# A change to a kernel

A Trainium2 kernel in raw Bass. Each change is traced through the code before it is run; then its result is given, and at the end why.

## The inputs

From the reference program:

~~~python
D_MODEL = 1024
BATCH = 1
SEQ = 512
DEPTH = 2
CHUNK = 64
MEM_LEN = 256
HEAD_DIM = 64
EPS = 1e-6
X_HEADS = 4
X_WIDTH = X_HEADS * HEAD_DIM
TOK_WIDTH = D_MODEL - X_WIDTH
GMLP_BLOCK = 128
A_GROUPS = 4
A_GC = TOK_WIDTH // A_GROUPS
B_HEADS = TOK_WIDTH // HEAD_DIM
B_KV_HEADS = 3
B_GROUP = B_HEADS // B_KV_HEADS
KV_WIDTH = B_KV_HEADS * HEAD_DIM
WINDOW = 128
WINDOW_CHUNKS = WINDOW // CHUNK
ROPE_THETA = 500000.0
ROPE_DIM = HEAD_DIM // 4
D_FF = 4 * D_MODEL
N_A = (DEPTH + 1) // 2
N_B = DEPTH // 2
kernel_name = "hybrid_gmlp_swa_sink_memxattn_trunk"
_drawn_inputs = setup_inputs
def setup_inputs(seed: int = 0) -> dict:
    key = jax.random.key(seed)
    ks = jax.random.split(key, 24)
    f32 = jnp.float32
    nrm = lambda k, shape, scale: jax.random.normal(k, shape, f32) * scale
    gain = lambda k, shape: 1.0 + 0.02 * jax.random.normal(k, shape, f32)
    x = jax.random.normal(ks[0], (BATCH, SEQ, D_MODEL), f32)
    mem = jax.random.normal(ks[1], (BATCH, MEM_LEN, D_MODEL), f32)
    offset = jax.random.randint(ks[2], (BATCH, 1), 0, 64) * CHUNK
    positions = (offset + jnp.arange(SEQ, dtype=jnp.int32)[None, :]).astype(jnp.int32)
    return {
        "x": x,
        "mem": mem,
        "positions": positions,
        "ln_mix": gain(ks[3], (DEPTH, D_MODEL)),
        "ln_mem": gain(ks[4], (DEPTH, D_MODEL)),
        "w_mem_kv": nrm(ks[5], (DEPTH, D_MODEL, 2 * X_WIDTH), D_MODEL ** -0.5),
        "xq_norm": gain(ks[6], (DEPTH, HEAD_DIM)),
        "xk_norm": gain(ks[7], (DEPTH, HEAD_DIM)),
        "ln_mlp": gain(ks[8], (DEPTH, D_MODEL)),
        "w_up": nrm(ks[9], (DEPTH, D_MODEL, D_FF), D_MODEL ** -0.5),
        "w_down": nrm(ks[10], (DEPTH, D_FF, D_MODEL), D_FF ** -0.5),
        "a_w_in": nrm(ks[11], (N_A, D_MODEL, 2 * TOK_WIDTH + X_WIDTH), D_MODEL ** -0.5),
        "a_ln_g": gain(ks[12], (N_A, TOK_WIDTH)),
        "a_ln_b": nrm(ks[13], (N_A, TOK_WIDTH), 0.02),
        "a_w_s": nrm(ks[14], (N_A, A_GROUPS, GMLP_BLOCK, GMLP_BLOCK), 0.5 * GMLP_BLOCK ** -0.5),
        "a_b_s": gain(ks[15], (N_A, A_GROUPS, GMLP_BLOCK)),
        "a_w_out": nrm(ks[16], (N_A, TOK_WIDTH + X_WIDTH, D_MODEL), D_MODEL ** -0.5),
        "b_w_in": nrm(ks[17], (N_B, D_MODEL, TOK_WIDTH + 2 * KV_WIDTH + X_WIDTH), D_MODEL ** -0.5),
        "b_q_norm": gain(ks[18], (N_B, HEAD_DIM)),
        "b_k_norm": gain(ks[19], (N_B, HEAD_DIM)),
        "b_sinks": nrm(ks[20], (N_B, B_HEADS), 0.5),
        "b_w_out": nrm(ks[21], (N_B, TOK_WIDTH + X_WIDTH, D_MODEL), D_MODEL ** -0.5),
    }
def setup_inputs(seed=0):
    import zlib
    import numpy as np
    out = dict(_drawn_inputs(seed))
    spreads = {}
    factors = {'ln_mix': 4.149,
     'ln_mem': 8.0,
     'xq_norm': 8.0,
     'xk_norm': 8.0,
     'a_ln_g': 8.0,
     'a_ln_b': 8.0,
     'a_b_s': 5.319,
     'b_q_norm': 8.0,
     'b_k_norm': 8.0,
     'b_sinks': 8.0}
    for name, (base, spread) in spreads.items():
        noise = np.random.default_rng([zlib.crc32(name.encode()), seed]).standard_normal(out[name].shape)
        drawn = base * np.exp(spread * noise) if base else spread * noise
        out[name] = __import__('jax').numpy.asarray(drawn.astype(out[name].dtype))
    for name, factor in factors.items():
        out[name] = (out[name] * factor).astype(out[name].dtype)
    return out
~~~

## The kernel

This version passes the check below. Parts that the changes do not touch are left out, as marked.

~~~python
from contextlib import ExitStack
import numpy as np
import concourse.bass as bass
from concourse import mybir
F32 = mybir.dt.float32
F32R = mybir.dt.float32r
I32 = mybir.dt.int32
ALU = mybir.AluOpType
ACT = mybir.ActivationFunctionType
AX = mybir.AxisListType.X
P = 128
D = 1024
SEQ = 512
DEPTH = 2
MEM = 256
HD = 64
XH = 4
XW = XH * HD
TOK = D - XW
GROUPS = 4
GC = TOK // GROUPS
HEADS = TOK // HD
KVH = 3
CHUNK = 64
DFF = 4 * D
ROPE_DIM = HD // 4
ROPE_THETA = 500000.0
EPS = 1e-6
QK_SCALE = HD ** -0.5
KT = D // P
TT = SEQ // P
MT = MEM // P
TOKT = TOK // P
QUARTERS = DFF // D
SLOTS = 4
SWA_UNITS = KVH * TT
CROSS_UNITS = 2 * XH
SPATIAL_LAG = 3
H_MEMK = [0, 2]
H_MEMV = [4, 6]
H_L0 = 8
H_XQ = [H_L0, H_L0 + 2 + 2 * TOKT + KT + 2 * QUARTERS * KT]
H_V0 = H_XQ[0] + 2
H_U0 = H_V0 + TOKT
H_OUT0 = H_U0 + TOKT
H_MLP0 = H_OUT0 + KT
H_V1 = H_XQ[1] + 2
H_K1 = H_V1 + 2
H_Q1 = H_K1 + KVH
H_OUT1 = H_Q1 + TOKT
H_MLP1 = H_OUT1 + KT
H_OUT = [H_OUT0, H_OUT1]
H_MLP = [H_MLP0, H_MLP1]
HALVES = H_MLP1 + 2 * QUARTERS * KT
PAIRS = (HALVES + 1) // 2
assert H_XQ[1] == H_MLP0 + 2 * QUARTERS * KT and HALVES == 179
assert H_V1 % SLOTS <= SLOTS - 2 and all(h % 2 == 0 for h in (*H_MEMV, H_V0))
def plan_turns():
    order, used = [], {}
    def turn(name, *halves):
        for h in halves:
            used[h] = len(order)
        order.append(name)
    turn("MK0", 0, 1)
    turn("MK1", 2, 3)
    turn("MV0", 4, 5)
    turn("MS")
# ... lines 68 to 76 stand in the diff
            if (c, t) == (0, 0):
                turn("XS0")
                turn("RB0")
    for i in range(TOKT):
        turn(f"U{i}", H_U0 + i)
        if i >= SPATIAL_LAG:
            turn(f"SV{i - SPATIAL_LAG}")
    for i in range(TOKT - SPATIAL_LAG, TOKT):
        turn(f"SV{i}")
    for layer in range(DEPTH):
        if layer == 1:
            turn("XQ1_0", H_XQ[1])
            turn("XQ1_1", H_XQ[1] + 1)
            turn("NS2")
            for t in range(TT):
                turn(f"V1_{t}", *((H_V1, H_V1 + 1) if t == TT - 1 else ()))
                if t == 0:
                    turn("XS1")
            for g in range(KVH):
                turn(f"K{g}", H_K1 + g)
            turn("Q0", H_Q1)
            turn("KS")
            for i in range(1, TOKT):
                turn(f"Q{i}", H_Q1 + i)
                if i <= KVH:
                    turn(f"KB{i - 1}")
                if i % 2:
                    turn(f"QS{i // 2}")
            for w in range(SWA_UNITS):
                turn(f"SA{w}")
                turn(f"SB{w}")
        for d in range(KT):
            turn(f"OUT{layer}_{d}", H_OUT[layer] + d)
        h = H_MLP[layer]
        for t in range(KT):
            turn(f"UP{layer}_0_{t}", h + t)
            if t == 1:
                turn(f"NS{1 + 2 * layer}")
        h += KT
        for q in range(QUARTERS):
            for t in range(KT):
                turn(f"DN{layer}_{q}_{t}", h)
                h += 1
            if q < QUARTERS - 1:
                for t in range(KT):
                    turn(f"UP{layer}_{q + 1}_{t}", h)
                    h += 1
    return {n: i for i, n in enumerate(order)}, used
TURN, USED_UP = plan_turns()
# ... lines 126 to 149 left out
def build(nc, xT, memT, pos, W, cols_d, tabs_d, ln_d, bsx_d, wsT_d, out):
    with ExitStack() as ctx:
# ... lines 152 to 162 left out
        w_raw = sb("w_raw", [P, SLOTS, KT * P])
        w_hi = sb("w_hi", [P, KT, SLOTS * P], F32R)
        w_lo = sb("w_lo", [P, KT, SLOTS * P], F32R)
# ... lines 166 to 186 left out
        def carve(n, begin=None):
            if begin is not None:
                at[0] = begin
# ... lines 190 to 196 left out
        u0 = carve(TOKT * SEQ).rearrange("p (i t) -> p i t", i=TOKT)
        ln_gb = carve(2 * TOK).rearrange("p (s c) -> p s c", s=2)
        bsx = carve(TOKT * P).rearrange("p (i t) -> p i t", i=TOKT)
# ... lines 200 to 202 left out
        q1 = carve(TOKT * SEQ).rearrange("p (i t) -> p i t", i=TOKT)
        k1 = carve(KVH * SEQ).rearrange("p (i t) -> p i t", i=KVH)
        v1 = [carve(TT * KVH * HD).rearrange("p (t c) -> p t c", t=TT) for _ in range(2)]
        rot_s = carve(2 * SEQ).rearrange("p (b t) -> p b t", b=2)
        swapped = [rot_s[:, 0, :], rot_s[:, 1, :], x_sq[:, 0, :], x_sq[:, 1, :]]
        k_sq = carve(KVH * SEQ).rearrange("p (b t) -> p b t", b=KVH)
        ang, turns_n, far_t, pos_f = (q1[:, i, :] for i in range(4))
# ... lines 210 to 216 left out
        n_root = cols_of(TT)
# ... lines 218 to 234 left out
        ks_a = cols_of(TT * KVH)
        ks_b = cols_of(TT * KVH)
        ks_r = cols_of(TT * KVH)
# ... lines 238 to 256 left out
        first_loaded = [sem(f"first_loaded{i}") for i in range(SLOTS)]
# ... lines 258 to 272 left out
        pT_act, pT_dve = sem("pT_act"), sem("pT_dve")
        hid_hi_done, hid_done = sem("hid_hi_done"), sem("hid_done")
        v0_gelu, ln_stats, v0_normed, v0_done = (sem(n) for n in ("v0_gelu", "ln_stats", "v0_normed", "v0_done"))
        u_done, gated_done = sem("u_done"), sem("gated_done")
        sin_arg, trig_done = sem("sin_arg"), sem("trig_done")
        swap_zeroed, rot_cos, rotated = sem("swap_zeroed"), sem("rot_cos"), sem("rotated")
        swap_in = [sem(f"swap_in{i}") for i in range(4)]
        hid_squared, x_updated = sem("hid_squared"), sem("x_updated")
        dve_step = sem("dve_step")
        block = ctx.enter_context(nc.Block())
        HID_L = KT + QUARTERS * KT
        X_L = QUARTERS * KT
        ROOT = {n: i + 1 for i, n in enumerate(["xs0", "ln", "xs1", "ks", "qs"])}
        DIAG_TURN = {"n0": "RB0", "kb0": "KB0", "kb1": "KB1", "kb2": "KB2"}
        DIAG = {n: i + 1 for i, n in enumerate(DIAG_TURN)}
        def bank(t):
            return t % ACC
        def acc_of(name):
            return acc[:, bank(TURN[name]), :]
        def release(ins, name):
            ins.then_inc(acc_free[bank(TURN[name])], 1)
        def wait_read(eng, name):
            eng.wait_ge(acc_free[bank(TURN[name])], TURN[name] // ACC + 1)
        def slot(h, n=1):
            s = h % SLOTS
            return slice(s * P, (s + n) * P)
        @block.sync
        def _(sp):
            def load(pair, free, sems):
                sp.wait_ge(w_ready, free)
                sp.dma_start(w_raw[:, 2 * sems:2 * sems + 2, :].rearrange("p s n -> p (s n)"),
                             W[bass.ds(pair, 1), :, :].rearrange("o p n -> p (o n)")
                             if not isinstance(pair, int) else W[pair, :, :]).then_inc(w_loaded[sems], 16)
            def first(h):
                sp.dma_start(w_raw[:, h, :], W[h // 2, :, (h % 2) * KT * P:(h % 2 + 1) * KT * P]).then_inc(
                    first_loaded[h], 16)
            def load_mem(i):
                sp.dma_start(mem_in[:, 2 * i:2 * i + 2, :], memT[:, 2 * i:2 * i + 2, :]).then_inc(mem_loaded[i], 16)
            n = KT * P // 2
            sp.dma_start(w_raw[:, 0, 0:n], W[0, :, 0:n]).then_inc(part_loaded, 16)
            sp.dma_start(cols[:], cols_d).then_inc(cols_in, 16)
            load_mem(0)
            sp.dma_start(w_raw[:, 0, n:2 * n], W[0, :, n:2 * n]).then_inc(first_loaded[0], 16)
            first(1)
            for i in range(1, 4):
                load_mem(i)
            first(2)
            first(3)
            load(2, 2, 0)
# ... lines 322 to 331 stand in the diff
            sp.wait_ge(stored, 16 * KT)
        @block.gpsimd
        def _(pool):
            pool.memset(ones[:], 1.0).then_inc(ones_set, 1)
            pool.memset(eps_share[:], EPS * HD / D).then_inc(eps_set, 1)
            def split(h, done):
                pool.wait_ge(w_hi_done, done)
                o = w_lo[:, :, slot(h)]
                pool.tensor_tensor(o, w_raw[:, h % SLOTS, :].rearrange("p (k n) -> p k n", k=KT),
                                   w_hi[:, :, slot(h)].bitcast(F32), ALU.subtract).then_inc(w_ready, 1)
            def splits(a, b):
                for h in range(a, b):
                    split(h, h + 1)
            def add_square(n, k):
                c = KT * n + k
                pool.wait_ge(x_squared, c + 1)
                if k == 0:
                    pool.wait_ge(turn_done, TURN[f"NS{n - 1}"] + 1)
                    pool.tensor_copy(sq_sum[:], x_sq[:, 0, :]).then_inc(sq_added, 1)
                else:
                    pool.wait_ge(sq_added, c)
                    pool.tensor_tensor(sq_sum[:], sq_sum[:], x_sq[:, k % 2, :], ALU.add).then_inc(sq_added, 1)
            def mlp(layer):
                h0 = H_MLP[layer]
                ahead = SLOTS
                splits(h0 + ahead, h0 + KT + ahead)
                body = h0 + KT + ahead
                with pool.Fori(0, QUARTERS - 1) as q:
                    for j in range(2 * KT):
                        split(body + j, q * (2 * KT) + (body + j + 1))
            def mlp_end(layer):
                body = H_MLP[layer] + KT + SLOTS + 2 * KT * (QUARTERS - 1)
                for t in range(KT):
                    if body + t < HALVES:
                        split(body + t, body + t + 1)
                    if layer < DEPTH - 1 and t >= 1:
                        add_square(2 * (layer + 1), t - 1)
                if layer < DEPTH - 1:
                    add_square(2 * (layer + 1), KT - 1)
            pool.wait_ge(w_ready, 1)
            splits(1, H_U0 + SLOTS + 1)
            for t in range(TT - 1):
                pool.wait_ge(v0_normed, t + 1)
                pool.tensor_tensor(v0[:, t, :], v0[:, t, :], ln_gb[:, 1, :], ALU.add).then_inc(v0_done, 1)
            def gate(i):
                wait_read(pool, f"SV{i}")
                pool.wait_ge(u_done, i + 1)
                pool.tensor_tensor(gated[:, i % 2, :], gated[:, i % 2, :], u0[:, i, :],
                                   ALU.mult).then_inc(gated_done, 1)
            for i in range(1, TOKT):
                split(H_U0 + SLOTS + i, H_U0 + SLOTS + i + 1)
                if i >= SPATIAL_LAG:
                    gate(i - SPATIAL_LAG)
            for i in range(TOKT - SPATIAL_LAG, TOKT):
                gate(i)
            for layer in range(DEPTH):
                if layer == 1:
# ... lines 389 to 405 stand in the diff
                                           inv[:, 4 * (w % 2):4 * (w % 2) + 4].unsqueeze(2).broadcast_to([P, 4, P]),
                                           ALU.mult).then_inc(pn_swa, 1)
                for d in range(KT):
                    split(H_OUT[layer] + SLOTS + d, H_OUT[layer] + SLOTS + d + 1)
                    if d >= 1:
                        add_square(1 + 2 * layer, d - 1)
                add_square(1 + 2 * layer, KT - 1)
                mlp(layer)
                mlp_end(layer)
        @block.scalar
        def _(act):
            eps = cols[:, C_EPS:C_EPS + 1]
            def split_hi(h, loaded, s):
                if isinstance(h, int) and h < SLOTS:
                    act.wait_ge(first_loaded[h], 16)
                else:
                    act.wait_ge(w_loaded[s // 2], loaded)
                act.activation(w_hi[:, :, slot(h)], w_raw[:, s, :].rearrange("p (k n) -> p k n", k=KT),
                               ACT.Copy).then_inc(w_hi_done, 1)
            nexth = [0]
            def weights(after=None, end=HALVES):
                while nexth[0] < end:
                    h = nexth[0]
                    if h >= SLOTS:
                        if after is None or USED_UP[h - SLOTS] > TURN[after]:
                            return
                        act.wait_ge(turn_done, USED_UP[h - SLOTS] + 1)
                    split_hi(h, 16 * (h // SLOTS), h % SLOTS)
                    nexth[0] += 1
            def ready(name):
                act.wait_ge(turn_done, TURN[name] + 1)
                return acc_of(name)
            def root(name, out_, in_):
                act.activation(out_, in_, ACT.Sqrt, bias=eps, scale=1.0 / HD).then_inc(root_done, 1)
            def root_of_turn(name, out_, n):
                release(act.activation(out_, ready(name)[:, 0:n], ACT.Sqrt, bias=eps, scale=1.0 / D), name)
            def prepare_hi(n, k, gain):
                act.activation(xg_hi[:, k, :], x[:, k, :], ACT.Identity,
                               scale=cols[:, gain + k:gain + k + 1]).then_inc(xg_hi_done, 1)
                if KT * n + k >= 2:
                    act.wait_ge(sq_added, KT * n + k - 1)
                act.activation(x_sq[:, k % 2, :], x[:, k, :], ACT.Square).then_inc(x_squared, 1)
            def q_evacuate(name, dst, gain, sq):
                src = ready(name)
                act.activation(dst, src, ACT.Identity, scale=cols[:, gain:gain + 1])
                release(act.activation(sq, src, ACT.Square), name)
            def cross_exp(layer, u):
                U = CROSS_UNITS * layer + u
                i, th, h2 = u // 4, (u // 2) % 2, u % 2
# ... lines 455 to 471 left out
            def cross_out(layer, i):
# ... lines 473 to 475 left out
                act.activation(hid_hi[:, TOKT + i, :], o_bank[:], ACT.Copy).then_inc(hid_hi_done, 1)
# ... lines 477 to 482 left out
                    cross_out(layer, (s - 6) // 4)
            def mlp_up(layer, q, t, tn, b, n_read):
                act.wait_ge(turn_done, tn + 1)
                act.wait_ge(hid_done, (q * KT) + (HID_L * layer + KT + t - 1))
                act.activation(relu[:, t % 2, :], acc[:, b, :], ACT.Relu).then_inc(acc_free[b], 1)
                act.wait_ge(acc_free[b], n_read)
                act.activation(hid_hi[:, t, :], relu[:, t % 2, :], ACT.Square).then_inc(hid_hi_done, 1)
            for part, loaded, done in ((0, part_loaded, part_hi), (1, first_loaded[0], w_hi_done)):
                ks = slice(part * KT // 2, (part + 1) * KT // 2)
                act.wait_ge(loaded, 16)
                act.activation(w_hi[:, ks, slot(0)], w_raw[:, 0, :].rearrange("p (k n) -> p k n", k=KT)[:, ks, :],
                               ACT.Copy).then_inc(done, 1)
            nexth[0] = 1
            act.wait_ge(cols_in, 16)
            for k in range(KT):
                act.wait_ge(mem_loaded[k // 2], 16)
                act.activation(hid_hi[:, k, 0:MEM], mem_in[:, k, :], ACT.Identity,
                               scale=cols[:, C_MEM[0] + k:C_MEM[0] + k + 1]).then_inc(mem_hi, 1)
                if k == 1:
                    weights(None, 2)
            weights()
            act.dma_start(tabs[:], tabs_d).then_inc(tabs_in, 16)
            for i in range(4):
                act.activation(mem_sq[:, 2 * i:2 * i + 2, :], mem_in[:, 2 * i:2 * i + 2, :],
                               ACT.Square).then_inc(memsq_done, 1)
            for l in range(DEPTH):
                src = ready(f"MK{l}")
                act.activation(kmem[:, l, :, :], v3(src, 2), ACT.Identity,
                               scale=cols[:, C_XK[l]:C_XK[l] + 1])
                release(act.activation(k_sq0[:, l, :], src, ACT.Square), f"MK{l}")
                weights(f"MK{l}")
                for k in range(l * KT // 2, (l + 1) * KT // 2):
                    if k % 2 == 0:
                        act.wait_ge(x_loaded[k // 2], 16)
                    prepare_hi(0, k, C_MIX[0])
            act.dma_start(ln_gb, ln_d.unsqueeze(0).broadcast_to([P, 2, TOK])).then_inc(ln_in, 16)
            act.dma_start(bsx, bsx_d).then_inc(ln_in, 16)
            act.dma_start(wsT, wsT_d).then_inc(ln_in, 16)
            def mem_values(l):
                src = ready(f"MV{l}")
                act.wait_ge(mem_r_ready, 1)
                for m in range(MT):
                    ins = act.activation(vmem[:, l, m, :], src[:, m * XW:(m + 1) * XW], ACT.Identity,
                                         scale=mem_r[:, m:m + 1])
                release(ins, f"MV{l}")
                weights(f"MV{l}")
            root_of_turn("MS", mem_ms, MT)
            mem_values(0)
            for l in range(DEPTH):
                name = f"KN{l}"
# ... lines 533 to 542 stand in the diff
            s = 0
            for c in range(TOKT // 2):
                for t in range(TT):
                    if s < CROSS_UNITS + 3:
                        cross_step(0, s)
                    s += 1
                    weights(f"V0_{c}_{t}")
            for t in range(TT):
                wait_read(act, f"V0_{TOKT // 2 - 1}_{t}")
                act.activation(v0[:, t, :], v0[:, t, :], ACT.Gelu).then_inc(v0_gelu, 1)
            act.wait_ge(ln_stats, 1)
            act.activation(ln_root, ln_mv.rearrange("p (t s) -> p t s", s=2)[:, :, 1], ACT.Sqrt,
                           bias=eps).then_inc(root_done, 1)
            def u_gelu(i):
                wait_read(act, f"U{i}")
                act.activation(u0[:, i, :], u0[:, i, :], ACT.Gelu).then_inc(u_done, 1)
            def gate_hi(i):
                act.wait_ge(gated_done, i + 1)
                act.activation(hid_hi[:, i, :], gated[:, i % 2, :], ACT.Copy).then_inc(hid_hi_done, 1)
            for i in range(TOKT):
                weights(f"U{i}")
                u_gelu(i)
                if i >= SPATIAL_LAG:
                    gate_hi(i - SPATIAL_LAG)
            for i in range(TOKT - SPATIAL_LAG, TOKT):
                gate_hi(i)
            for layer in range(DEPTH):
                if layer == 1:
                    for i in range(2):
                        q_evacuate(f"XQ1_{i}", qx[:, i, :], C_XQ[1], qx_sq[:, i, :])
                        weights(f"XQ1_{i}")
                    root_of_turn("NS2", n_root, TT)
                    act.wait_ge(n2_ready, 1)
                    for t in range(TT):
                        release(act.activation(v1[1][:, t, :], ready(f"V1_{t}")[:, 0:KVH * HD], ACT.Identity,
                                               scale=n_r[:, t:t + 1]), f"V1_{t}")
                        weights(f"V1_{t}")
                    for t in range(TT):
                        wait_read(act, f"V1_{t}")
                    act.dma_start(v1[0][CHUNK:P, :, :], v1[1][0:CHUNK, :, :]).then_inc(v_shifted, 16)
# ... lines 583 to 606 stand in the diff
                    cross_step(1, 0)
                    cross_step(1, 1)
                    for i in range(1, TOKT):
# ... lines 610 to 616 stand in the diff
                    wait_read(act, f"QS{KVH - 1}")
                    root("qs", qs_b, qs_a)
                    def swa_exp(w):
                        g, j = divmod(w, TT)
                        b = w % 2
                        act.wait_ge(neg_m_done, 2 * CROSS_UNITS + w + 1)
                        if w >= 2:
                            act.wait_ge(t_done, 2 * CROSS_UNITS + w - 1)
                        for e in range(4):
                            name = ("SA", "SB")[e // 2] + str(w)
                            c = j * HEADS + 4 * g + e
                            ins = act.activation(probs[:, b, e * P:(e + 1) * P],
                                                 acc_of(name)[:, (e % 2) * P:(e % 2 + 1) * P], ACT.Exp,
                                                 bias=neg_m[:, 4 * b + e:4 * b + e + 1], scale=qs_r[:, c:c + 1],
                                                 accum_out=sums[:, 4 * b + e:4 * b + e + 1])
                            if e % 2:
                                release(ins, name)
                        act.activation(sink_e[:, 4 * b:4 * b + 4], sink_d[:, 4 * b:4 * b + 4],
                                       ACT.Exp).then_inc(sink_exp, 1)
                    def swa_out(m):
                        g, jj = divmod(m, 2)
                        act.wait_ge(o_done, 2 * CROSS_UNITS + 2 * m + 2)
                        act.activation(
                            hid_hi[:, 2 * g:2 * g + 2, 2 * jj * P:(2 * jj + 2) * P].rearrange("p i (j t) -> p j i t", j=2),
                            swa_o(m).rearrange("p (j i t) -> p j i t", j=2, i=2), ACT.Copy).then_inc(hid_hi_done, 1)
                    for w in range(SWA_UNITS):
                        swa_exp(w)
                        if w >= 4 and w % 2 == 0:
                            swa_out((w - 4) // 2)
                    for m in range(SWA_UNITS // 2 - 2, SWA_UNITS // 2):
                        swa_out(m)
                if layer == 1:
                    act.wait_ge(rotated, KVH + TOKT)
                for d in range(KT):
                    weights(f"OUT{layer}_{d}")
                    wait_read(act, f"OUT{layer}_{d}")
                    prepare_hi(1 + 2 * layer, d, C_MLP[layer])
                if layer == 0:
                    act.dma_start(pos_i, pos.unsqueeze(0).broadcast_to([P, SEQ])).then_inc(pos_in, 16)
                for t in range(KT):
                    name = f"UP{layer}_0_{t}"
                    tn = TURN[name]
                    mlp_up(layer, 0, t, tn, bank(tn), tn // ACC + 1)
                    weights(name)
                body = TURN[f"DN{layer}_0_0"]
                hb = H_MLP[layer] + KT + SLOTS
                assert nexth[0] == hb
                with act.Fori(0, QUARTERS - 1) as q:
                    for j in range(2 * KT):
# ... lines 666 to 672 left out
                        split_hi(h, q * (2 * KT // SLOTS * 16) + 16 * (h // SLOTS), h % SLOTS)
# ... lines 674 to 684 left out
        def _(dve):
# ... lines 686 to 700 left out
            def norm_factors(name):
                wait_read(dve, name)
                link(dve.reciprocal(n_r, n_root))
# ... lines 704 to 734 left out
            def cross_step(layer, s):
# ... lines 736 to 739 left out
                if s == 6 or s == 10:
                    i = (s - 6) // 4
                    dve.wait_ge(hid_hi_done, HID_L * layer + i + 1)
                    dve.tensor_tensor(hid_lo[:, TOKT + i, :], o_bank[:], hid_hi[:, TOKT + i, :].bitcast(F32),
# ... lines 744 to 812 left out
            norm_factors("NS0")
            step = 0
            for c in range(TOKT // 2):
# ... lines 816 to 860 left out
            for i in range(TOKT):
# ... lines 862 to 867 left out
            for i in range(TOKT - SPATIAL_LAG, TOKT):
                gate_lo(i - 2)
                sv_add(i)
            gate_lo(TOKT - 2)
            gate_lo(TOKT - 1)
# ... lines 873 to 877 left out
            def rotation_angles(step):
# ... lines 879 to 882 left out
                elif step == 1:
# ... lines 884 to 886 left out
                elif step in (2, 4):
                    round_of(turns_n, ang, 1.0 / TWO_PI)
                elif step in (3, 5):
# ... lines 890 to 898 left out
            for layer in range(DEPTH):
                if layer == 1:
                    norm_factors("NS2")
                    dve.wait_ge(sq_added, 3 * KT)
                    for b in swapped:
                        dve.memset(b, 0.0).then_inc(swap_zeroed, 1)
# ... lines 905 to 907 left out
                    release(dve.tensor_tensor(v3(ks_a, TT), v3(ready("KS")[:, 0:TT * KVH], TT), along(n_r2, KVH),
                                              ALU.mult), "KS")
                    dve.wait_ge(trig_done, 2)
                    def rotate_tile(tile, n):
                        b = swapped[n % 4]
                        dve.wait_ge(swap_in[n % 4], 64 * (n // 4 + 1))
                        link(dve.tensor_tensor(b, b, sin_t, ALU.mult))
                        dve.wait_ge(rot_cos, n + 1)
                        dve.tensor_tensor(tile, tile, b, ALU.add).then_inc(rotated, 1)
                    def key_scale(g):
                        name = f"KB{g}"
                        dve.wait_ge(rotated, g + 1)
                        release(dve.tensor_tensor(k1[:, g, :], k1[:, g, :], ready(name), ALU.mult), name)
# ... lines 921 to 924 left out
                    for g in range(KVH):
                        rotate_tile(k1[:, g, :], g)
                    dve.wait_ge(root_done, ROOT["ks"])
                    link(dve.reciprocal(ks_b, ks_b))
                    link(dve.tensor_tensor(v3(ks_r, TT), v3(ks_b, TT), along(n_r, KVH), ALU.mult))
# ... lines 930 to 933 left out
                    for i in range(1, TOKT):
                        if i <= KVH:
# ... lines 936 to 939 left out
                        rotate_tile(q1[:, i - 1, :], KVH + i - 1)
# ... lines 941 to 943 left out
                    rotate_tile(q1[:, TOKT - 1, :], KVH + TOKT - 1)
# ... lines 945 to 1018 left out
                with dve.Fori(0, QUARTERS - 1) as q:
# ... lines 1020 to 1033 left out
        def _(pe):
# ... lines 1035 to 1072 left out
            def norm_sums(n):
                out_ = open_turn(f"NS{n}")
                pe.wait_ge(sq_added, KT * (n + 1))
                for t in range(TT):
                    ins = pe.matmul(out_[:, t:t + 1], sq_sum[:, t * P:(t + 1) * P], ones[:, 0:1], start=True, stop=True)
                close(ins)
# ... lines 1079 to 1092 left out
            def cross_scores(layer, u):
                U = CROSS_UNITS * layer + u
                i, th, h2 = u // 4, (u // 2) % 2, u % 2
                po = slice(h2 * HD, (h2 + 1) * HD)
# ... lines 1097 to 1116 left out
            def cross_values(layer, u):
# ... lines 1118 to 1123 left out
                for m in range(MT):
                    ins = pe.matmul(o_bank[h2 * HD:(h2 + 1) * HD, th * 2 * P:(th + 1) * 2 * P],
                                    vmem[:, layer, m, h * HD:(h + 1) * HD],
# ... lines 1127 to 1138 left out
                b = bank(TURN[f"UP{layer}_{q}_{t}"])
                pe.wait_ge(acc_free[b], free)
                pe.wait_ge(w_ready, w_count)
                close(project(acc[:, b, :], h, xg_hi, xg_lo, before=None if norm is None else
                              lambda k: pe.wait_ge(xg_lo_done, KT * norm + k + 1)))
            def down(layer, t, h, w_count, b, free, hid_base):
                pe.wait_ge(acc_free[b], free)
                pe.wait_ge(w_ready, w_count)
                close(project(acc[:, b, :], h, hid_hi, hid_lo,
                              before=(lambda k: pe.wait_ge(hid_done, hid_base + (k + 1))) if t == 0 else None))
            def mem_ready(h, l, k):
                if h == 0 and k == 0:
                    pe.wait_ge(part_lo, 1)
                if h == 0 and k == KT // 2:
                    pe.wait_ge(w_ready, 1)
                pe.wait_ge(mem_lo, KT * l + k + 1)
            def mem_keys(l):
                out_ = open_turn(f"MK{l}")
                for i in range(2):
                    h = H_MEMK[l] + i
                    if h:
                        pe.wait_ge(w_ready, h + 1)
                    ins = project(out_[:, i * MEM:(i + 1) * MEM], h, hid_hi, hid_lo, s=slice(l * MEM, (l + 1) * MEM),
                                  before=lambda k: mem_ready(h, l, k))
                close(ins)
            for l in range(DEPTH):
                mem_keys(l)
            def mem_values(l):
                out_ = open_turn(f"MV{l}")
                h = H_MEMV[l]
                pe.wait_ge(w_ready, h + 2)
                for m in range(MT):
                    for k in range(KT):
                        s = slice(l * MEM + m * P, l * MEM + (m + 1) * P)
                        ins = split_product(out_[:, m * XW:(m + 1) * XW], both(hid_hi, hid_lo, k, s),
                                            weight(h, k, 2), k == 0, k == KT - 1)
                close(ins)
            mem_values(0)
            out_ = open_turn("MS")
            pe.wait_ge(ones_set, 1)
            pe.wait_ge(memsq_added, 1)
            for m in range(MT):
                ins = pe.matmul(out_[:, m:m + 1], mem_sq[:, 0, m * P:(m + 1) * P], ones[:, 0:1], start=True, stop=True)
            close(ins)
            pe.wait_ge(tabs_in, 16)
            pe.wait_ge(eps_set, 1)
            for l in range(DEPTH):
                out_ = open_turn(f"KN{l}")
                wait_read(pe, f"MK{l}")
# ... lines 1188 to 1196 stand in the diff
                    project_tokens(f"V0_{c}_{t}", H_V0 + 2 * c, t, 2 * P)
                    if (c, t) == (0, 0):
                        cross_squares(0)
                        spread("RB0", "n0")
                    if step < CROSS_UNITS + 3:
                        cross_step(0, step)
                    step += 1
            def spatial(i):
                out_ = open_turn(f"SV{i}")
                pe.wait_ge(v0_done, TT)
                pe.wait_ge(wsT_masked, 1)
                lo, hi = i * P // GC, ((i + 1) * P - 1) // GC
                for n in range(TT):
                    for g in range(lo, hi + 1):
                        a, z = max(g * GC, i * P), min((g + 1) * GC, (i + 1) * P)
                        ins = pe.matmul(out_[a - i * P:z - i * P, n * P:(n + 1) * P], v0[:, n, a:z], wsT[:, g, :],
                                        start=True, stop=True)
                close(ins)
            for i in range(TOKT):
                project_x(f"U{i}", H_U0 + i)
                if i >= SPATIAL_LAG:
                    spatial(i - SPATIAL_LAG)
            for i in range(TOKT - SPATIAL_LAG, TOKT):
                spatial(i)
            for layer in range(DEPTH):
                if layer == 1:
                    project_x("XQ1_0", H_XQ[1], norm=2)
                    project_x("XQ1_1", H_XQ[1] + 1)
                    norm_sums(2)
                    for t in range(TT):
                        project_tokens(f"V1_{t}", H_V1, t, KVH * HD)
                        if t == 0:
                            cross_squares(1)
                    for g in range(KVH):
                        project_x(f"K{g}", H_K1 + g)
                    project_x("Q0", H_Q1)
                    out_ = open_turn("KS")
                    for g in range(KVH):
                        wait_read(pe, f"K{g}")
                        for t in range(TT):
                            ins = pe.matmul(out_[:, t * KVH + g:t * KVH + g + 1], k_sq[:, g, t * P:(t + 1) * P],
                                            blocks[:, 0:1], start=True, stop=True)
                    close(ins)
                    def query_squares(g):
                        out_ = open_turn(f"QS{g}")
                        for i in range(2):
                            for t in range(TT):
                                ins = pe.matmul(v3(out_[:, 4 * t:4 * t + 4], 2)[:, :, i],
                                                qx_sq[:, i, t * P:(t + 1) * P], blocks, start=True, stop=True)
# ... lines 1246 to 1248 left out
                    for i in range(1, TOKT):
                        project_x(f"Q{i}", H_Q1 + i)
                        if i <= KVH:
                            spread(f"KB{i - 1}", f"kb{i - 1}")
                        cross_step(1, 2 * i)
                        if i % 2:
                            for j in (i - 1, i):
                                wait_read(pe, f"Q{j}")
                            query_squares(i // 2)
                        cross_step(1, 2 * i + 1)
                    def swa_scores(w):
                        g, j = divmod(w, TT)
                        if j == 0:
                            wait_read(pe, f"KB{g}")
                            pe.wait_ge(rotated, KVH + 2 * g + 2)
                        for e in range(2):
                            out_ = open_turn(f"S{'AB'[e]}{w}")
                            po = slice(e * HD, (e + 1) * HD)
                            for i in range(2):
                                for c in range(2):
                                    first = j * P + (c - 1) * CHUNK
                                    skip = max(0, -first)
                                    ins = pe.matmul(out_[c * CHUNK:(c + 1) * CHUNK, i * P + skip:(i + 1) * P],
                                                    q1[po, 2 * g + i, j * P + c * CHUNK:j * P + (c + 1) * CHUNK],
                                                    k1[po, g, first + skip:first + P], start=True, stop=True)
# ... lines 1274 to 1284 left out
                    def swa_values(w):
# ... lines 1286 to 1297 left out
                        for c in range(2):
                            cs = slice(c * CHUNK, (c + 1) * CHUNK)
                            for e in range(2):
                                ins = pe.matmul(o[e * HD:(e + 1) * HD, jj, :, cs], v1[c][:, j, g * HD:(g + 1) * HD],
# ... lines 1302 to 1312 left out
                if layer == 0:
                    ready_at = {6: 1, 7: 2} | {i: 3 + i for i in range(TOKT)}
                else:
                    ready_at = {6: 1, 7: 2} | {i: 4 + 2 * (i // 2) for i in range(TOKT)}
# ... lines 1317 to 1319 left out
                order = [6, 7, *range(TOKT)]
                outs = []
                for d in range(SLOTS):
# ... lines 1323 to 1325 left out
                for d in range(SLOTS):
                    close(project(outs[d], h + d, hid_hi, hid_lo, order[-late:], heads_ready if d == 0 else None,
                                  start=False))
                for d in range(SLOTS, KT):
# ... lines 1330 to 1342 left out
                with pe.Fori(0, QUARTERS - 1) as q:
# ... lines 1344 to 1358 left out
def lay_out(a):
# ... lines 1360 to 1368 left out
    kv = KVH * HD
    for l, w_out in ((0, a["a_w_out"][0]), (1, a["b_w_out"][0])):
# ... lines 1371 to 1374 left out
        else:
            add(bin_[:, TOK + 2 * kv:])
            add(np.concatenate([bin_[:, TOK + kv:TOK + 2 * kv], np.zeros((D, 2 * P - kv), f)], 1))
            for g in range(KVH):
                k = bin_[:, TOK + g * HD:TOK + (g + 1) * HD]
# ... lines 1380 to 1386 left out
    halves = np.concatenate([halves, np.zeros((2 * PAIRS - HALVES, P, KT * P), f)], 0)
    weights = halves.reshape(PAIRS, 2, P, KT * P).transpose(0, 2, 1, 3).reshape(PAIRS, P, 2 * KT * P)
# ... lines 1389 to 1396 left out
    half = ROPE_DIM // 2
    freq = np.power(f(ROPE_THETA), -np.arange(0, ROPE_DIM, 2, dtype=f) / f(ROPE_DIM))
    for p in range(P):
        if p % HD < ROPE_DIM:
            cols[p, C_FREQ] = freq[p % HD % half] * (-1 if p % HD < half else 1)
    cols[:, C_EPS] = EPS
    cols[:, C_EPS_SQ] = EPS * EPS
    cols[:, C_SINK:] = a["b_sinks"][0].reshape(KVH, 2, 2).transpose(0, 2, 1).reshape(1, HEADS)
    tabs = np.zeros((P, 2, P), f)
    tabs[:, 0] = np.eye(P, dtype=f)
    for p in range(P):
        tabs[p, 1, p // HD * HD:(p // HD + 1) * HD] = 1.0
    channel_group = np.arange(TOK) // GC
    bsx = a["a_b_s"][0][channel_group].reshape(TOKT, P, P).transpose(1, 0, 2)
# ... lines 1411 to 1430 left out
~~~

## The check

Each version is built for the chip and then run in the instruction-level simulator with its race detector on. The run must end, and the outputs must be finite and agree with the reference within bounds. A version can fail by a data race, a semaphore race, a deadlock, NaN or inf, wrong values, a read of memory that it has not written, or a refusal by the build. The simulator fills memory that was never written with NaN and refuses most reads of bytes that still belong to an earlier tile.

## Change 1, to the kernel above

~~~diff
--- before.py
+++ after.py
@@ -68,9 +68,9 @@
     turn("KN0")
     turn("KN1")
     turn("MV1", 6, 7)
-    turn("NS0")
     turn("XQ0_0", H_XQ[0])
     turn("XQ0_1", H_XQ[0] + 1)
+    turn("NS0")
     for c in range(TOKT // 2):
         for t in range(TT):
             turn(f"V0_{c}_{t}", *((H_V0 + 2 * c, H_V0 + 2 * c + 1) if t == TT - 1 else ()))
@@ -322,10 +322,32 @@
             for i in range(4):
                 sp.dma_start(x[:, 2 * i:2 * i + 2, :], xT[:, 2 * i:2 * i + 2, :]).then_inc(x_loaded[i], 16)
             load(3, 4, 1)
-            assert PAIRS % 2 == 0
-            with sp.Fori(2, PAIRS // 2) as i:
-                for s in range(2):
-                    load(2 * i + s, 4 * i + (2 * s - 2), s)
+            def stream(begin, end):
+                with sp.Fori(begin // 2, end // 2) as i:
+                    for s in range(2):
+                        load(2 * i + s, 4 * i + (2 * s - 2), s)
+            def swap(n):
+                name, tile = (f"K{n}", k1[:, n, :]) if n < KVH else (f"Q{n - KVH}", q1[:, n - KVH, :])
+                wait_read(sp, name)
+                if n >= 4:
+                    sp.wait_ge(rotated, n - 3)
+                elif n == 0:
+                    sp.wait_ge(swap_zeroed, 4)
+                half = ROPE_DIM // 2
+                for head in (0, HD):
+                    for a, b in ((0, half), (half, 0)):
+                        sp.dma_start(swapped[n % 4][head + a:head + a + half, :],
+                                     tile[head + b:head + b + half, :]).then_inc(swap_in[n % 4], 16)
+            first_pair = (H_K1 + 6) // 2
+            last_pair = first_pair + (KVH + TOKT + 1) // 2 + 1
+            assert PAIRS % 2 == first_pair % 2 == last_pair % 2 == 0
+            stream(4, first_pair)
+            for pair in range(first_pair, last_pair):
+                load(pair, 2 * pair - 2, pair % 2)
+                for h in (2 * pair - 6, 2 * pair - 5):
+                    if h < H_K1 + KVH + TOKT:
+                        swap(h - H_K1)
+            stream(last_pair, PAIRS)
             for k in range(KT):
                 sp.wait_ge(x_updated, DEPTH * X_L - KT + k + 1)
                 sp.dma_start(out[:, k, :], x[:, k, :]).then_inc(stored, 16)
@@ -389,17 +411,14 @@
                     def cos_part(tile, n):
                         pool.wait_ge(swap_in[n % 4], 64 * (n // 4 + 1))
                         pool.tensor_tensor(tile, tile, cos_t, ALU.mult).then_inc(rot_cos, 1)
-                    splits(H_XQ[1] + SLOTS, H_Q1 + 2)
+                    splits(H_XQ[1] + SLOTS, H_K1 + SLOTS)
                     pool.wait_ge(trig_done, 2)
-                    for g in range(KVH):
-                        cos_part(k1[:, g, :], g)
-                    split(H_Q1 + 2, H_Q1 + 3)
-                    split(H_Q1 + 3, H_Q1 + 4)
-                    for i in range(1, TOKT):
-                        split(H_Q1 + 3 + i, H_Q1 + 4 + i)
-                        cos_part(q1[:, i - 1, :], KVH + i - 1)
-                    cos_part(q1[:, TOKT - 1, :], KVH + TOKT - 1)
-                    split(H_OUT1 + 3, H_OUT1 + 4)
+                    tiles = [k1[:, g, :] for g in range(KVH)] + [q1[:, i, :] for i in range(TOKT)]
+                    for n in range(KVH + TOKT):
+                        split(H_K1 + SLOTS + n, H_K1 + SLOTS + n + 1)
+                        if n:
+                            cos_part(tiles[n - 1], n - 1)
+                    cos_part(tiles[-1], KVH + TOKT - 1)
                     for w in range(SWA_UNITS):
                         pool.wait_ge(inv_done, w + 1)
                         pool.tensor_tensor(v3(probs[:, w % 2, :], 4), v3(probs[:, w % 2, :], 4),
@@ -533,10 +552,10 @@
                 release(act.activation(k_sq0[:, l, :], ready(name), ACT.Sqrt, bias=cols[:, C_EPS_SQ:C_EPS_SQ + 1],
                                        scale=1.0 / HD), name)
             mem_values(1)
-            root_of_turn("NS0", n_root, TT)
             for i in range(2):
                 q_evacuate(f"XQ0_{i}", qx[:, i, :], C_XQ[0], qx_sq[:, i, :])
                 weights(f"XQ0_{i}")
+            root_of_turn("NS0", n_root, TT)
             wait_read(act, "XS0")
             root("xs0", xs_b, xs_a)
             release(act.activation(r_row[:], ready("RB0"), ACT.Copy), "RB0")
@@ -583,24 +602,11 @@
                     act.dma_start(v1[0][0:CHUNK, 1:TT, :], v1[1][CHUNK:P, 0:TT - 1, :]).then_inc(v_shifted, 16)
                     wait_read(act, "XS1")
                     root("xs1", xs_b, xs_a)
-                    def swap(tile, name, n):
-                        wait_read(act, name)
-                        if n >= 4:
-                            act.wait_ge(rotated, n - 3)
-                        elif n == 0:
-                            act.wait_ge(swap_zeroed, 4)
-                        half = ROPE_DIM // 2
-                        for head in (0, HD):
-                            for a, b in ((0, half), (half, 0)):
-                                act.dma_start(swapped[n % 4][head + a:head + a + half, :],
-                                              tile[head + b:head + b + half, :]).then_inc(swap_in[n % 4], 16)
                     for g in range(KVH):
                         q_evacuate(f"K{g}", k1[:, g, :], C_BK, k_sq[:, g, :])
-                        swap(k1[:, g, :], f"K{g}", g)
                         weights(f"K{g}")
                     act.wait_ge(turn_done, TURN["XS1"] + 1)
                     q_evacuate("Q0", q1[:, 0, :], C_BQ, qx_sq[:, 0, :])
-                    swap(q1[:, 0, :], "Q0", KVH)
                     weights("Q0")
                     wait_read(act, "KS")
                     root("ks", ks_b, ks_a)
@@ -610,7 +616,6 @@
                         if i >= 2:
                             act.wait_ge(turn_done, TURN[f"QS{i // 2 - 1}"] + 1)
                         q_evacuate(f"Q{i}", q1[:, i, :], C_BQ, qx_sq[:, i % 2, :])
-                        swap(q1[:, i, :], f"Q{i}", KVH + i)
                         weights(f"Q{i}")
                         cross_step(1, 2 * i)
                         cross_step(1, 2 * i + 1)
@@ -1188,9 +1193,9 @@
                 pe.matmul(out_, same_head, k_sq0[:, l, :], start=True, stop=False)
                 close(pe.matmul(out_, eps_share[:], mem_sq[:, 0:1, :].broadcast_to([P, 2, MEM]), start=False, stop=True))
             mem_values(1)
-            norm_sums(0)
             project_x("XQ0_0", H_XQ[0], norm=0)
             project_x("XQ0_1", H_XQ[0] + 1)
+            norm_sums(0)
             step = 0
             for c in range(TOKT // 2):
                 for t in range(TT):
~~~

### Trace

1. Hunks in order.
 - `plan_turns`: NS0 moves behind XQ0_0 and XQ0_1, which shifts three turn numbers and their `acc` banks.
 - SP: the weight loop becomes `stream(4, first_pair)`, an unrolled part with `swap(n)`, then `stream(last_pair, PAIRS)`. It touches `w_raw`, `w_loaded`, `swapped`, `swap_in`, `k1` and `q1`.
 - Pool: splits and `cos_part` are interleaved anew (`w_lo`, `w_ready`, `rot_cos`).
 - ACT: `root_of_turn("NS0", ...)` moves behind the XQ0 evacuations; the `swap` definition and its three call sites go.
 - PE: `norm_sums(0)` moves behind both `project_x` calls.

2. Constants: H_XQ[1]=94, H_V1=96, H_K1=98, H_Q1=101, H_OUT1=107, H_MLP1=115, HALVES=179, PAIRS=90. Then `first_pair` = 104//2 = 52 and `last_pair` = 52+5+1 = 58. All three are even, so the assert holds.

3. Is every pair loaded once, under the right wait? `stream(4,52)` runs i=2..25, pairs 4..51. The unrolled part gives 52..57, and `stream(58,90)` gives 58..89. The wait 4i+2s-2 equals 2·pair-2 in both forms. Pair 52 waits for `w_ready` 102, so halves 100 and 101, which held its slots, have been split. `w_loaded[0]` after pair 52 has had pairs 2,4,...,52: 26 loads, 416. `split_hi(104)` waits for 16·26 = 416. The integer form of `load` is already used by `load(2, 2, 0)`. Counts agree.

4. Which swaps come where? Pair 52 yields h=98,99 (n=0,1); 53: n=2,3; 54: n=4,5; 55: n=6,7; 56: n=8 only, since 107 is not below 107; 57: none. All nine occur once and in order, so the `swap_in` targets 64·(n//4+1) hold.

5. Pool split totals: `splits(98,102)`, then `split(102+n)` for n=0..8, ending at 110. The OUT loop starts at 107+4 = 111. Before the change the last one was also 110. No half is missing or doubled, and `done` is h+1 throughout.

6. Can SP, Pool and ACT wait in a ring? First trips: load 52 needs splits through 101, which precede `trig_done` in Pool's stream. swap(0) needs K0 evacuated, hence half 98. Pool does split(102), split(103), then cos(0), which needs only swap(0). Split 103 needs `weights("K1")` on ACT, and ACT no longer waits for any swap there. Load 53 needs `w_ready` 104, i.e. split 103, which stands before cos(0).

7. Middle trip: swap(4) follows load 54, which needs split 105 (n=3, before cos(2)). ACT makes half 105 in `weights("Q0")`, ahead of its KS wait. swap(4) waits for `rotated` 1, i.e. cos(0), done earlier. Split 106 needs `USED_UP[102]`, turn Q1, and pair 53, loaded. Split 108 needs pair 54, loaded ahead of swap(4).

8. Last trips: load 55 needs split 107 (n=5, ahead of cos(4)). Split 109 (n=7) needs turn Q4 and pair 54. Load 56 needs `w_ready` 110, so split 109; before it Pool has only cos(5), whose swap is issued. swap(8) needs `rotated` 5, so cos(4). Split 110 needs pair 55, issued before swap(6). Load 57 needs split 111, after the SWA loop on Pool, but no swap follows it and halves through 113 are loaded. In general cos(n-1) follows split(102+n), and its swap needs at most split 101+(n-1). No ring in these three streams.

9. Does the later cos close a ring through DVE? cos(3) now follows split 106, which needs turn Q1 and ACT's `weights("Q1")`; formerly 105. In iteration i≤3 the DVE loop appears to wait on KB{i-1} first, which PE issues after Q{i}. ACT reaches `weights("Q1")` after `cross_step(1, 0)` and `cross_step(1, 1)`. Whether DVE has served those before its rotate of q1[0] lies in lines 930-943, left out. PE and ACT both place steps 0 and 1 before their loops, and DVE has an omitted block at the same place. For i=4,5, ACT reaches `weights(Qi)` after step 2i-1, paired with the previous DVE iteration if the same scheme holds. The printed lines show no cycle; this stays the open spot.

10. Data order of the swap DMA on SP. The source tile is written by the first activation in `q_evacuate`, while `release` sits on the second. The Trainium skill states that ScalarE's queue is strict FIFO, with engine-attached updates on completion; `kmem` is handed over in the same way, from the first of two activations. `wait_read(sp, name)` therefore covers the tile. The counter for a bank advances once per turn, so turn//ACC+1 means this turn.

11. Removed waits on ACT: `wait_read(act, name)`, `swap_zeroed` 4 and `rotated` n-3. Did ACT's later writes lean on them? `prepare_hi` writes `x_sq`, which is `swapped[2]` and `[3]`, but `act.wait_ge(rotated, KVH + TOKT)` stands before it. ACT does not write `rot_s`. `q1[0..3]` served as angle scratch; the handover uses `sin_arg` and `trig_done`, whose ACT lines are left out, and q_evacuate of K0 never had the swap wait before it. On SP, `swap_zeroed` is waited for at n=0, before every later swap.

12. Reuse of `swapped[n % 4]`: n=4 writes after `rotated` 1, meaning tile 0's add is complete; n=8 after `rotated` 5. In-place `cos_part` waits for all four DMAs (64), so reading and overwriting the tile are ordered. The Trainium skill states that only the full count shows a DMA has landed, and 64 is full for one tile since the next group on that semaphore comes only after it has been consumed.

13. NS0 move. PE order MV1, XQ0_0, XQ0_1, NS0 matches `plan_turns` and ACT's order. XQ0_0 takes `norm=0`, the argument that makes it wait on `xg_lo_done`; the body of `project_x` is left out, but the argument was there before, and `sq_added` never stood for `xg_lo`. `sq_sum` stays until `add_square(1, 0)`, which waits for turn NS0.

14. Could early writes of `qx` and `qx_sq` collide with squares being summed? Layer 1 already evacuates XQ1 before `root_of_turn("NS2", ...)`, so that order is in use with the same buffers. PE's KN reads precede XQ0 on its queue. DVE's `norm_factors("NS0")` waits for the read of NS0, whose inputs need none of its results. XS0 and RB0 still follow NS0.

15. Weighing: no certain fault appears. The riskiest new access is SP's DMA read of `k1`/`q1`, closed by `wait_read(sp, name)` with ACT's FIFO. The remaining doubt is a ring through DVE's omitted lines in step 9. The forecast is a pass.

Verdict before the run: it passes the check (chance of passing: 84 in 100).

### Result

The version passed the check.

## Why change 1 passed

A near version deadlocked:

~~~text
DeadlockException: Deadlock detected!
simulate(): machine quiescent with 30 timeline(s) still parked — deadlock:
  core 0 I-111: parked on SemWait { wait: SyncWait { sync_type: semaphore, id: 124, ant_name: Some("w_ready"), wait_mode: sem_ge_imm, wait_value: Some(104), wait_reg: None }, receive_overhead_ns: 0 }
  core 0 I-1318: parked on SemWait { wait: SyncWait { sync_type: semaphore, id: 150, ant_name: Some("neg_m_done"), wait_mode: sem_ge_imm, wait_value: Some(9), wait_reg: None }, receive_overhead_ns: 4 }
[cut]
~~~

From that version to this one:

~~~diff
--- before.py
+++ after.py
@@ -412,15 +412,12 @@
                         pool.wait_ge(swap_in[n % 4], 64 * (n // 4 + 1))
                         pool.tensor_tensor(tile, tile, cos_t, ALU.mult).then_inc(rot_cos, 1)
-                    splits(H_XQ[1] + SLOTS, H_Q1 + 2)
+                    splits(H_XQ[1] + SLOTS, H_K1 + SLOTS)
                     pool.wait_ge(trig_done, 2)
-                    for g in range(KVH):
-                        cos_part(k1[:, g, :], g)
-                    split(H_Q1 + 2, H_Q1 + 3)
-                    split(H_Q1 + 3, H_Q1 + 4)
-                    for i in range(1, TOKT):
-                        split(H_Q1 + 3 + i, H_Q1 + 4 + i)
-                        cos_part(q1[:, i - 1, :], KVH + i - 1)
-                    cos_part(q1[:, TOKT - 1, :], KVH + TOKT - 1)
-                    split(H_OUT1 + 3, H_OUT1 + 4)
+                    tiles = [k1[:, g, :] for g in range(KVH)] + [q1[:, i, :] for i in range(TOKT)]
+                    for n in range(KVH + TOKT):
+                        split(H_K1 + SLOTS + n, H_K1 + SLOTS + n + 1)
+                        if n:
+                            cos_part(tiles[n - 1], n - 1)
+                    cos_part(tiles[-1], KVH + TOKT - 1)
                     for w in range(SWA_UNITS):
                         pool.wait_ge(inv_done, w + 1)
~~~

The place most exposed to a break is the ring between SP's weight loads and Pool's splits, now that SP also issues the swaps. SP runs `load(pair, 2 * pair - 2, pair % 2)` before each pair of swaps. Pair 53 waits for `w_ready` 104, meaning half 103 is split, and swap(2) stands behind that load.

The near version's Pool ran `splits(H_XQ[1] + SLOTS, H_Q1 + 2)`, halves 98 to 102, so `w_ready` stopped at 103. It then ran `cos_part` for all three key tiles before `split(H_Q1 + 2, H_Q1 + 3)`, half 103. `cos_part` of tile 2 needs swap(2), swap(2) needs load 53, and load 53 needs half 103. The message shows a wait on `w_ready` 104. It names no engine, but this is likely SP's load 53. The wait on `neg_m_done` 9 is likely a layer 1 cross unit stuck behind it.

This version runs `split(H_K1 + SLOTS + n, H_K1 + SLOTS + n + 1)` before `cos_part(tiles[n - 1], n - 1)`. Tile m therefore follows split 103+m (tile 8, after the loop, follows the last split, 110), while its swap needs at most split 101+m. The deciding rule, that each engine runs its waits in program order so a cycle of waits never ends, follows from the code and the message. The near version on a chip: not run.

The trace in hindsight. Steps 6 to 8 decided it, above all "In general cos(n-1) follows split(102+n), and its swap needs at most split 101+(n-1)". That is the exact margin that the near version lacks for tile 2.

Step 7, "`rotated` 1, i.e. cos(0)": DVE's ADD in `rotate_tile` increments `rotated`; cos(0) is just one of its inputs.
Step 8, "Pool has only cos(5)": between split 107 and split 109 Pool runs cos(4), split 108 and cos(5). Swaps 4 and 5 are both issued by then.

Step 9 rests on left-out DVE lines, and its claim that PE places steps 0 and 1 before its loop is not printed either. The pass settles its doubt about a ring through DVE in the simulator. Steps 11 and 13 also lean on left-out lines.

To carry over. When DMAs that another engine waits for are moved onto a queue that also waits for that engine's progress, compare, for each such DMA, the count its queue needs before it with the count the other engine has reached before it waits.
